# A change to a kernel

A Trainium2 kernel in raw Bass. Each change is traced through the code before it is run; then its result is given, and at the end why.

## The inputs

From the reference program:

~~~python
D_MODEL = 1024
BATCH = 1
SEQ = 1024
DEPTH = 1
DEC_BATCH = 8
DEC_SEQ = 1
PAST_LEN = 2048
PAGE_SIZE = 128
HEAD_DIM = 64
A_HEADS = 8
KV_HEADS = 2
GROUP = A_HEADS // KV_HEADS
CMP_STRIDE = 16
CMP_LEN = 2 * CMP_STRIDE
SEL_BLOCK = 64
N_SELECT = 16
WINDOW = 512
Q_BLOCK = 128
ATTN_SCALE = HEAD_DIM ** -0.5
B_HEADS = 8
B_DK = 128
B_DV = 64
HGRN_CHUNK = 32
D_FF = 4 * D_MODEL
DEEPNORM_ALPHA = (2.0 * DEPTH) ** 0.25
DEEPNORM_BETA = (8.0 * DEPTH) ** -0.25
LN_EPS = 1e-5
NEG = -1e30
FORCE = 1e6
Q_A = A_HEADS * HEAD_DIM
KV_A = 2 * KV_HEADS * HEAD_DIM
GATE_A = 3 * A_HEADS
Q_B = B_HEADS * B_DK
F_B = B_HEADS * B_DK
I_B = B_HEADS * B_DV
G_B = B_HEADS * B_DV
MERGE = 2 * D_MODEL
SPLITS = (Q_A, KV_A, KV_A, KV_A, GATE_A, Q_B, F_B, I_B, G_B, MERGE)
D_IN = Q_A + 3 * KV_A + GATE_A + Q_B + F_B + I_B + G_B + MERGE
kernel_name = 'nsa_hgrn2_deepnorm_hybrid_step'
~~~

The reference program's inputs, by name, type and shape:

~~~text
x_prompt: float32 [1, 1024, 1024]
x_sample: float32 [8, 1, 1024]
cache_cmp_kv: float32 [1, 160, 128, 2, 2, 64]
cache_sel_kv: float32 [1, 160, 128, 2, 2, 64]
cache_win_kv: float32 [1, 8, 512, 2, 2, 64]
state_hgrn: float32 [1, 8, 8, 128, 64]
page_table: int32 [8, 16]
w_in: float32 [1, 1024, 6424]
cmp_w: float32 [1, 2, 32, 64, 64]
cmp_pos: float32 [1, 2, 32, 64]
hgrn_lb_logits: float32 [2, 1024]
hgrn_norm_g: float32 [1, 64]
w_br_a: float32 [1, 512, 1024]
w_br_b: float32 [1, 512, 1024]
w_out: float32 [1, 1024, 1024]
ln1_g: float32 [1, 1024]
ln1_b: float32 [1, 1024]
w_up: float32 [1, 1024, 4096]
w_down: float32 [1, 4096, 1024]
ln2_g: float32 [1, 1024]
ln2_b: float32 [1, 1024]
~~~

## The kernel

This version passes the check below. Parts that the changes do not touch are left out, as marked.

~~~python
from contextlib import ExitStack
import numpy as np
import concourse.bass as bass
from concourse import mybir
F32 = mybir.dt.float32
F32R = mybir.dt.float32r
BF16 = mybir.dt.bfloat16
I32 = mybir.dt.int32
U32 = mybir.dt.uint32
ALU = mybir.AluOpType
ACT = mybir.ActivationFunctionType
AX = mybir.AxisListType
P = 128
D = 1024
KD = D // P
SEQ = 1024
NQ = SEQ // P
NB = 8
T = SEQ + NB
HD = 64
# ... lines 21 to 23 left out
STRIDE = 16
NCMP_P = SEQ // STRIDE
NCMP_S = PAST // STRIDE
CMP_LEN = 32
WINDOW = 512
# ... lines 29 to 32 left out
DV = 64
CH = 32
# ... lines 35 to 40 left out
NROW = NB * 8
# ... lines 42 to 60 left out
    row = np.arange(NROW)
# ... lines 62 to 73 left out
    at, out = 0, []
# ... lines 75 to 79 left out
def positions():
    end = STRIDE * np.arange(NCMP_P) + CMP_LEN - 1
    return np.concatenate([np.arange(SEQ), end, end]).astype(np.float32)[None, :]
RANK_C, RANK_J = 8, 5
RANK_TABLE = {}
def block_order():
    p, row = np.arange(P), np.arange(NROW)
# ... lines 87 to 98 left out
    at, out = 0, []
# ... lines 100 to 105 left out
def decode_biases():
    slope = 2.0 ** -(np.arange(NROW) % 8 + 1.0)
    l, c = np.arange(STRIDE), np.arange(NCMP_S)
    sel = slope[:, None, None] * (STRIDE * c[None, None, :] + l[None, :, None] - PAST)
    wpos = PAST - WINDOW + 4 * np.arange(P)[None, None, :] + np.arange(4)[None, :, None]
    win = np.where(PAST - wpos < WINDOW, slope[:, None, None] * (wpos - PAST), NEG)
    cmp = np.where(c < NCMP_S - 1, slope[:, None] * (STRIDE * c + CMP_LEN - 1 - PAST), NEG)
    zero = np.zeros((NROW, 1))
    return np.concatenate([sel.reshape(NROW, -1), zero, win.reshape(NROW, -1), zero, cmp], axis=1).astype(np.float32)
class Steps:
    def __init__(self, eng, sem):
        self.eng, self.sem, self.n = eng, sem, 0
    def __call__(self, ins):
        ins.then_inc(self.sem, 1)
        self.n += 1
        self.eng.wait_ge(self.sem, self.n)
def hybrid_step(nc, x_p, x_s, c_cmp, c_sel, c_win, state, table, w_in, cmp_w, cmp_pos, lb_logits, norm_g,
                w_br_a, w_br_b, w_out, ln1_g, ln1_b, w_up, w_down, ln2_g, ln2_b, consts, kpos, dbias, before_d,
                y_p, y_s_out, cmp_p, sel_p, win_p, hg_p, cmp_s, sel_s, win_s, hg_s):
    with ExitStack() as ctx:
# ... lines 126 to 132 left out
        def const(name, rows=P):
            at, n = CONSTS[name]
            return K[0:rows, at:at + n]
        ident = const("ident")
        at, n = CONSTS["cmpmask"]
# ... lines 138 to 148 left out
        WR = 4
# ... lines 150 to 154 left out
        PS = ctx.enter_context(nc.psum_tensor("PS", [P, 8, 512], F32))
        xh_kept = nc.dram_tensor("x_high_kept", [P, KD * T], F32).ap().rearrange("p (k t) -> p k t", k=KD)
        vd_kept = nc.dram_tensor("v_decode_kept", [NB, HG * DV], F32).ap()
# ... lines 158 to 161 left out
        def view(at, *dims, rows=P):
            n = int(np.prod(dims))
            assert at + n <= ARENA, (at, n)
            v = arena[0:rows, at:at + n]
            names = "abcd"[:len(dims)]
            if len(dims) > 1:
                v = v.rearrange(f"p ({' '.join(names)}) -> p {' '.join(names)}",
                                **{names[i]: dims[i] for i in range(1, len(dims))})
            return v
        o = 0
        gates = view(o, NQ + 1, 24); o += (NQ + 1) * 24
        cw2 = view(o, 2, 8, P); o += 2 * 8 * P
        cpos = view(o, 2, 16); o += 32
        cb = view(o, 2, rows=HD); o += 2
        small = view(o, 64); o += 64
        kvd = view(o, 768, rows=NB); o += 768
# ... lines 178 to 183 left out
        tabi = view(o, NB, rows=PAGES).bitcast(I32); o += NB
        tabf = view(o, NB, rows=PAGES); o += NB
        o_kept = o = (o + 7) // 8 * 8
        hA = view(o, 10, T); o += 10 * T
# ... lines 188 to 190 left out
        PT = [view(o + 1024 * i, 2, 512) for i in range(3)]; o += 3 * 1024
        o = o_x + KD * T + 2 * KD * P
        o_cw = o
        cw64 = view(o, 2, STRIDE, P)
        xs = view(o, 3, D)
        o += 2 * STRIDE * P
        o_kc = o; o += 8 * NCMP_P
        kvV = view(o, NQ, 256); o += NQ * 256
        stage = view(o, 2, 512); o += 2 * 512
        assert o + 2 * HD <= ARENA
        vcN = view(o, 2, HD)
        poscmp = arena[64:65, o:o + 2 * NCMP_P]
# ... lines 203 to 209 stand in the diff
        xhA = rounded("x_high_att", arena_at, o_x, KD, T)
        xl = rounded("x_low", xT_at, 0, KD, T)
        whA = rounded("w_high_att", arena_at, o_x + KD * T, 2, KD, P)
        wl = rounded("w_low", wring_at, 0, WR, KD, P)
        kw_at = [[o_cw + SEQ, o_k1 + SEQ], [o_kept + 9 * T, o_x + 2 * SEQ + 5 * 1024]]
        kc_at = [[o_kc + 2 * NCMP_P * (2 * low + g) for g in range(2)] for low in range(2)]
        kw = [[rounded(("k_high_window", "k_low_window")[low] + str(g), arena_at, kw_at[low][g], kc_at[low][g] + 2 * NCMP_P - kw_at[low][g])
               for g in range(2)] for low in range(2)]
        k1 = [[rounded(f"k_high_twice{g}", arena_at, (o_cw, o_k1)[g], SEQ), kw[0][g][:, 0:SEQ]] for g in range(2)]
        k2 = [[rounded(f"k_low{g}", arena_at, o_kept + (7, 6)[g] * T, SEQ) for g in range(2)], [kw[1][g][:, 0:SEQ] for g in range(2)]]
        kc1, kc2 = [[kw[low][g][:, kc_at[low][g] - kw_at[low][g]:kc_at[low][g] - kw_at[low][g] + 2 * NCMP_P] for g in range(2)]
# ... lines 221 to 226 left out
        q2 = [rounded(f"q_high{two}", arena_at, o_kept + (5 - two) * T, SEQ) for two in range(2)]
# ... lines 228 to 239 left out
        cp_ps, cp_act, cp_dve = sem("cmp_parts_ready"), sem("cmp_copied_and_k_high"), sem("cmp_steps_dve")
# ... lines 241 to 252 left out
        units = [(wv, C_QA + P * i, P, hA[:, i, :], ACT.Copy) for i in range(4, 10)]
        units += [(wv, C_GLA, 24, hG, ACT.Sigmoid)]
        units += [(wv, C_QA + P * i, P, hA[:, i, :], ACT.Copy) for i in range(4)]
# ... lines 256 to 267 left out
        def blocks(j):
# ... lines 269 to 272 left out
            return [(1, P * b, P, P * (b - lo)) for b in range(lo, i + 1)] + [(2, 0, NCMP_P, P * (i + 1 - lo))]
# ... lines 274 to 293 left out
        def pad(j):
            c0 = 512 * first_bank(j) + blocks(j)[-1][3] + NCMP_P
            return range(c0, c0 + P - NCMP_P)
# ... lines 297 to 322 left out
        o = o_kept
        raw = view(o, 2, 8 * 256); o += 2 * 8 * 256
        raww = view(o - 4096, NB, 4, P)
        raw_seventh = view(o_kept + 8 * T, 1024)
# ... lines 327 to 333 left out
        P_win = view(o, NWIN, rows=NROW); o += NWIN
        P_cmp = view(o, NCMP_S, rows=NROW); o += NCMP_S
        P_sel = view(o, NSEL, rows=NROW)
        o += NSEL
        cmpbias = view(o, NCMP_S, rows=NROW); o += NCMP_S
# ... lines 339 to 417 left out
        at, n = CONSTS["causal"][0], NB * DV
# ... lines 419 to 553 left out
        NG = F_FF // (2 * P)
        NS = NG - 2
# ... lines 556 to 591 left out
        U_M = len(units)
# ... lines 593 to 627 left out
        def unit_done(n):
            if n < U_M:
                return u_ps, 3 * (n + 1)
            if n < U_U:
                i, part = (n - U_M) // 3, (n - U_M) % 3
# ... lines 633 to 659 left out
        def _(sp):
# ... lines 661 to 778 left out
            for g in range(NG):
# ... lines 780 to 789 left out
                rows = w_down[0, 2 * P * g:2 * P * (g + 1), :]
                if g < NS:
                    sp.dma_start(wd_raw.rearrange("p (j h) n -> p j (h n)", j=2), rows.rearrange("(j p) c -> p j c", p=P)
                                 ).then_inc(wd_in[g % 2], 16)
                else:
                    sp.dma_start(wdn[:, g % 2], rows.rearrange("(j p) c -> p j c", p=P)).then_inc(wd_in[g % 2], 16)
# ... lines 796 to 804 left out
            for half in range(2):
                sp.wait_ge(y_s, len(SHARED) + half + 1)
                cols = slice(512 * half, 512 * (half + 1))
# ... lines 808 to 824 left out
        def split_high(act, n, dst):
            m = units[n][2]
            act.wait_ge(w_in_s[n % WR], 32 * (n // WR + 1))
            act.activation(dst[:, :, 0:m], wring[:, n % WR, :, 0:m], ACT.Copy).then_inc(wh_act, 1)
        def split_low(dve, n, q, high):
            m = units[n][2]
            dve.wait_ge(wh_act, q + 1)
            dve.tensor_tensor(wl[:, n % WR, :, 0:m], wring[:, n % WR, :, 0:m], high[:, :, 0:m].bitcast(F32), ALU.subtract
                              ).then_inc(wl_dve, 1)
        def unit_matmuls(pe, n):
# ... lines 835 to 850 left out
            for ci, (c0, cn) in enumerate(CHUNKS):
# ... lines 852 to 854 left out
                if n < NU_ATT:
                    mm = split_product(pe, unit_out(x, m, cn), [whA[:, n % 2, k, 0:m] for k in range(KD)],
# ... lines 857 to 866 left out
        def _(pe):
            pe.wait_ge(c_in, 16)
            def turn_x(t):
                n = toks(t)
                pe.wait_ge(x_in[t % 3], 16 * (t // 3 + 1))
                for half in range(2):
                    if t >= 2:
                        pe.wait_ge(xt_dve, 2 * (t - 2) + half + 1)
                    for j in range(4):
                        k = 4 * half + j
                        mm = pe.transpose(PS[:, 4 + 2 * (t % 2) + half, P * j:P * j + n], xs[0:n, t % 3, P * k:P * (k + 1)],
                                          ident[0:n, 0:n])
                    mm.then_inc(xt_ps, 1)
            def first_unit(ci, half):
                c0, cn = CHUNKS[ci]
                tiles = range(4 * half, 4 * half + 4)
                mm = split_product(pe, unit_out(ci, P, cn), [whA[:, 0, k, :] for k in tiles], [wl[:, 0, k, :] for k in tiles],
# ... lines 884 to 895 left out
            turn_x(6)
            pe.wait_ge(xt_dve, 2 * 6)
            first_unit(1, 0)
            turn_x(7)
            turn_x(8)
            first_unit(1, 1)
            pe.wait_ge(xt_dve, 2 * (NQ + 1))
            first_unit(2, 0)
            first_unit(2, 1)
            def page_rows():
                pe.wait_ge(tab_dve, 1)
                pe.matmul(PS[:, 7, 0:NB], const("pagespread", PAGES), tabf, start=True, stop=True).then_inc(ix_ps, 1)
# ... lines 908 to 926 stand in the diff
                pe.wait_ge(ix_s, 2)
                for g in range(2):
                    mm = pe.transpose(PS[0:NCMP_P, 7, HD * g:HD * (g + 1)], cmpK[:, 2 + g, :], ident[0:HD, 0:HD])
                mm.then_inc(cp_ps, 1)
            def kv_turn(t):
                n = toks(t)
                if t == 0:
                    pe.wait_ge(cp_dve, 4)
                    pe.wait_ge(u_act, 3 * 7)
                if t >= 2:
                    pe.wait_ge(kt_dve, 5 * (t - 1))
                bank = 4 + 2 * (t % 2)
                for j in range(6):
                    mm = pe.transpose(PS[0:n, bank + j // 4, P * (j % 4):P * (j % 4 + 1)],
                                      hA[:, 4 + j, P * t:P * t + n], ident)
                    if j == 3:
                        mm.then_inc(kt_ps, 1)
# ... lines 944 to 955 stand in the diff
                        kv_turn(t)
            pe.wait_ge(kt_dve, 5 * NQ + 3)
            def scores(j):
                h, i, wc = job(j)
                if j % 16 == 0:
                    pe.wait_ge(q_s, 4 * (j // 16 + 1))
                    pe.wait_ge(q_row, 4 * (j // 16 + 1))
                if j % 64 == 0:
                    pe.wait_ge(ka_act, (2, 6)[h // 4])
                    pe.wait_ge(ka_dve, (4, 20)[h // 4])
                    pe.wait_ge(ka_pool, (2, 5)[h // 4])
                if j < 3:
# ... lines 968 to 970 left out
                if j == 2:
                    pe.wait_ge(cp_act, 2)
# ... lines 973 to 991 left out
                for br, g, k0, n, col in spans:
# ... lines 993 to 996 left out
                    for c, m in mine:
                        mm = pe.matmul(PS[:, first_bank(j) + c // 512, c % 512:c % 512 + P], mask("ident"), m, start=False,
                                       stop=True, skip_group_check=True)
                if joined:
                    out = PS[:, first_bank(j) + at // 512, at % 512:at % 512 + 2 * P].rearrange("p (b n) -> p b n", b=2)
                    pe.matmul(out, qa, window_and_compressed(0, g, k_last), start=True, stop=False, skip_group_check=True)
                    pe.matmul(out, qb, window_and_compressed(1, g, k_last), start=False, stop=True, skip_group_check=True)
                    pe.matmul(out[:, 0, :], mask("ident"), mask("causal"), start=False, stop=True, skip_group_check=True)
                if wc:
                    col = blocks(j)[-1][3]
                    cmp = PS[:, first_bank(j) + col // 512, col % 512:col % 512 + NCMP_P]
                    if not joined:
                        pe.matmul(cmp, qa, kc1[g][:, 0:NCMP_P], start=True, stop=False)
                        pe.matmul(cmp, qb, kc2[g][0:65, 0:NCMP_P], start=False, stop=True)
                    mm = pe.matmul(cmp, mask("ident"), mask("cmpmask", i, NCMP_P), start=False, stop=True,
                                   skip_group_check=True)
                mm.then_inc(ss_ps, 1)
            def turn(j, gi):
# ... lines 1015 to 1024 left out
                for b, (br, k0, n, col) in enumerate(groups(j)[gi]):
                    mm = pe.transpose(PS[:, 4 + turned % 2, P * b:P * (b + 1)], probs(j, col, P), ident)
                mm.then_inc(t_ps, 1)
            def pv(n):
# ... lines 1029 to 1035 left out
                for b, (br, k0, r, col) in enumerate(bl):
# ... lines 1037 to 1041 left out
                    for two in range(2):
                        c = P * ((br + 1) % 3)
                        mm = pe.matmul(PS[HD * two:HD * (two + 1), 6 + i % 2, c:c + P], v,
                                       PT[(2 * n + two) % 3][:, b // 4, P * (b % 4):P * (b % 4 + 1)],
                                       start=(wc == 0 and b == 0), stop=(br == 2 or b == len(bl) - 1 - wc),
                                       skip_group_check=True)
                mm.then_inc(pv_ps, 1)
            def turn_parts(n):
                pe.wait_ge(o_act, 2 * n + 1)
                for a in range(3):
                    mm = pe.transpose(PS[:, 6 + n % 2, P * a:P * (a + 1)], out_parts(n)[:, P * a:P * (a + 1)], ident)
                mm.then_inc(ot_ps, 1)
            def turn_sum(n):
                pe.wait_ge(os_dve, 2 * n + 2)
                pe.transpose(PS[:, 6 + n % 2, 3 * P:4 * P], out_sum(n), ident).then_inc(ot_ps, 1)
# ... lines 1057 to 1075 left out
            def window_turn(b):
# ... lines 1077 to 1080 left out
                for a in range(4):
                    mm = pe.transpose(PS[:, 4 + b % 2, P * a:P * (a + 1)], window_raw(b)[:, 256 * a:256 * a + P], ident)
# ... lines 1083 to 1125 left out
            def cmp_v_turn(b):
                pe.wait_ge(kv_d, b + 1)
                pe.transpose(PS[:, 4 + 2 * (b % 2), 256:384], vct[:, b % 2, :], ident).then_inc(vc_ps, 1)
# ... lines 1129 to 1159 left out
            for m in range(16):
# ... lines 1161 to 1174 left out
                if m in (7, 8):
                    pe.wait_ge(rank_s, 1)
                    blocked = mask16[:, :, :, :].rearrange("p c j f -> p (c j f)")[:, 0:4 * (NBLK_S - 1)]
                    for s in range(2):
                        mm = pe.matmul(PS[NROW * s:NROW * (s + 1), 2 + (m - 7), :], spread16[:, :],
                                       blocked.unsqueeze(1).to_broadcast([P, 4, P]), start=False, stop=(m == 7),
                                       skip_group_check=True)
                    mm.then_inc(rk_ps, 1)
                if m == 10:
# ... lines 1184 to 1188 left out
                    pe.transpose(PS[0:NB, 7, 0:NROW], pnew[:, 1, :], ident[0:NROW, 0:NROW]).then_inc(tw_ps, 1)
# ... lines 1190 to 1200 left out
            pe.transpose(PS[0:NB, 7, NROW:2 * NROW], pnew[:, 0, :], ident[0:NROW, 0:NROW]).then_inc(ts_ps, 1)
# ... lines 1202 to 1212 left out
            for i, step in enumerate(order):
# ... lines 1214 to 1222 left out
                for q in range(2):
                    for c in range(4):
                        w, v = decode_v(4 * q + c, step)
                        mm = pe.matmul(PS[32 * c:32 * c + 8, 5 + q, 0:P], w, v, start=(i == 0), stop=(i == 22),
                                       skip_group_check=True)
# ... lines 1228 to 1267 left out
            def state_out(h):
                pe.wait_ge(sd_pool, 3 * (h + 1))
                for b in range(NB):
                    mm = pe.matmul(decode_out(h), qz[:, h, b, :], sth[:, b, :], start=(b == 0), stop=(b == NB - 1),
                                   skip_group_check=True)
                mm.then_inc(dg_ps, 1)
            def out_inner(h, t):
# ... lines 1275 to 1277 left out
                for j in range(4):
                    rows = slice(CH * j, CH * (j + 1))
                    pe.matmul(PS[rows, 3 + wstep(h, 8) % 5, DV * t:DV * (t + 1)], atm[rows, t, :], vt[rows, t, DV * h:DV * (h + 1)],
                              start=(t == 0), stop=False, skip_group_check=True)
            def out_states(h, t):
                if t == 0:
                    pe.wait_ge(s_s, NCH * (h + 1) - 1)
                for j in range(4):
                    c = 4 * t + j
                    if c:
                        mm = pe.matmul(PS[CH * j:CH * (j + 1), 3 + wstep(h, 8) % 5, DV * t:DV * (t + 1)],
                                       qT[:, h % 2, CH * c:CH * (c + 1)], Sb[:, c - 1, :], start=False, stop=True,
                                       skip_group_check=True)
# ... lines 1291 to 1319 left out
            for h in range(HG):
# ... lines 1321 to 1337 left out
                for t in range(NQ):
                    for j in range(4):
                        rows = slice(CH * j, CH * (j + 1))
# ... lines 1341 to 1441 left out
            for p, t in enumerate(LN_ORDER):
# ... lines 1443 to 1461 left out
                elif p == 1:
# ... lines 1463 to 1466 left out
                    for k in (0, 2, 7):
                        for c in range(2 if k == 7 else 4):
                            j, half = c // 2, c % 2
                            mm = pe.matmul(PS[32 * c:32 * c + NB, 2, :], mT[:, k + j, at],
                                           wo[:, k + j, 512 * half:512 * (half + 1)], start=(k == 0 and c > 0),
                                           stop=(k == (2 if j else 7)), skip_group_check=True)
# ... lines 1473 to 1504 left out
            def down_decode(g):
                pe.wait_ge(wd_in[g % 2], 16 * (g // 2 + 1))
                pe.wait_ge(sqd_dve, 2 * (g + 1))
                for c in range(4):
                    j, half = c // 2, c % 2
                    rows = wd_raw[:, c, :] if g < NS else wdn[:, g % 2, j, 512 * half:512 * (half + 1)]
                    mm = pe.matmul(PS[32 * c:32 * c + NB, 4, :], ud[:, g % 2, j, :], rows,
                                   start=(g == 0), stop=(g == NG - 1), skip_group_check=True)
                mm.then_inc(dd_ps, 1)
            def down(g, p):
                pe.wait_ge(ul_dve, MIXED + 4 * g + p + 1)
                for m, (a, b, first) in enumerate(PRODUCTS):
# ... lines 1517 to 1521 left out
                    for i, (h, w) in enumerate(((hp_high[p][:, a - 1, :], wp_high[:, b, :]), (hp_high[p][:, a - 1, :], part_low(b)),
                                                (hp_low[p][:, a, :], wp_high[:, b, :]))):
                        mm = pe.matmul(PS[:, 5 + d % 3, :], h, w, start=(first and i == 0), stop=(i == 2), skip_group_check=True)
                    mm.then_inc(dn_ps, 1)
            def down_last():
                for e, (t, gs) in enumerate(LAST):
                    tk = slice(P * t, P * t + P)
# ... lines 1529 to 1531 left out
                    for half in range(2):
                        d, cols = last_sum(e, half), slice(512 * half, 512 * (half + 1))
# ... lines 1534 to 1549 left out
        def _(act):
            for t in range(NQ + 1):
                n = toks(t)
                if t == 3:
                    split_high(act, 0, whA[:, 0])
                for half in range(2):
                    act.wait_ge(xt_ps, 2 * t + half + 1)
                    act.activation(xhA[:, 4 * half:4 * half + 4, P * t:P * t + n],
                                   PS[:, 4 + 2 * (t % 2) + half, :].rearrange("p (j n) -> p j n", j=4)[:, :, 0:n], ACT.Copy
                                   ).then_inc(xt_act, 1)
            split_high(act, 1, whA[:, 1])
# ... lines 1561 to 1566 left out
            def stage_q(n, parts=range(4)):
                cols = slice(512 * (n % 2), 512 * (n % 2 + 1))
                for p in parts:
                    two = p // 2
                    if n >= 2 and p == 0:
                        act.wait_ge(ss_ps, 16 * (n - 1))
                    q = hA[HD * two:HD * (two + 1), n // 2, cols]
                    dst = q2[two][0:HD, cols] if p % 2 else q1[two][HD * two:HD * (two + 1), cols]
                    act.activation(dst, q, ACT.Copy, scale=HD ** -0.5).then_inc(q_s, 1)
            def stage_k(g, br, cols):
                act.activation(k1[g][br][0:HD, cols], hA[HD * g:HD * (g + 1), 6 + 2 * br, cols], ACT.Copy
                               ).then_inc(ka_act, 1)
            for n in range(NU_ATT):
                if 1 <= n < NU_ATT - 1:
                    act.wait_ge(u_ps, 3 * n)
                    split_high(act, n + 1, whA[:, (n + 1) % 2])
# ... lines 1583 to 1594 stand in the diff
                    ins.then_inc(cp_act, 1)
                if n == 6:
                    act.wait_ge(cp_ps, 2)
                    act.wait_ge(u_act, 3 * 5)
                    for br in range(2):
                        stage_k(0, br, slice(0, SEQ))
                if n == 9:
                    act.wait_ge(kc_dve, 2)
                    act.wait_ge(cp_ps, 3)
                if n == NU_ATT - 1:
                    act.wait_ge(kt_ps, 2 * (NQ + 1))
                    stage_q(0)
                    stage_q(1)
                    act.activation(small[:, 63:64], ident[:, 0:1], ACT.Exp)
                    act.wait_ge(ka_pool, 3)
                unit_copy(n)
            def exp(j):
# ... lines 1612 to 1624 left out
                else:
                    n = P * min(i + 1, 5)
                    for w, (c0, cn) in enumerate(((0, n), (n, NCMP_P))):
                        act.activation(probs(j, c0, cn), sc[:, c0:c0 + cn], ACT.Exp, bias=small[:, 16 * (j % 4) + w:16 * (j % 4) + w + 1],
                                       accum_out=sums(j // 4)[:, 4 * (1 - w) + two:4 * (1 - w) + two + 1]).then_inc(e_act, 1)
            def parts(n):
# ... lines 1631 to 1634 left out
                act.activation(out_parts(n), PS[:, 6 + n % 2, 0:3 * P], ACT.Copy).then_inc(o_act, 1)
            def out(n):
                pair, i = n // NQ, n % NQ
                act.wait_ge(ot_ps, 2 * n + 2)
                act.activation(aT[:, pair, P * i:P * (i + 1)], PS[:, 6 + i % 2, 3 * P:4 * P], ACT.Copy).then_inc(o_act, 1)
# ... lines 1640 to 1642 left out
            for j in range(NJ):
# ... lines 1644 to 1649 left out
                act.activation(PT[j % 3][:, 0, 0:n], PS[:, 4 + first_group[j] % 2, 0:n], ACT.Copy).then_inc(t_act, 1)
# ... lines 1651 to 1654 left out
                if j in K_HIGH_JOBS:
                    p = K_HIGH_JOBS.index(j)
                    stage_k(1, p // 2, slice(512 * (p % 2), 512 * (p % 2 + 1)))
# ... lines 1658 to 1661 left out
            def part1(b):
# ... lines 1663 to 1665 left out
                act.activation(tmp1, PS[HD:P, 4 + 2 * (b % 2):6 + 2 * (b % 2), 0:256].rearrange(
                    "p c (g n) -> p c g n", g=2), ACT.Copy).then_inc(kv_a, 1)
            for b in range(NB):
# ... lines 1669 to 1671 left out
                act.activation(ktd[:, b % 2, :], PS[:, 4 + b % 2, :], ACT.Copy).then_inc(d_act, 1)
                if b == 1:
                    out(NOUT - 1)
            for n in range(16):
# ... lines 1676 to 1678 left out
                for s in range(2):
# ... lines 1680 to 1682 left out
                    for g in range(2):
                        act.activation(xt_of(n, 0, s, g), PS[HD * g:HD * (g + 1), s, :].rearrange("p (q n) -> p q n", q=4),
                                       ACT.Copy).then_inc(cx_act, 1)
# ... lines 1686 to 1688 left out
            for m in range(16):
# ... lines 1690 to 1693 left out
                act.activation(ksel[m % 2][:, 0, :], PS[:, 4, :], ACT.Copy).then_inc(d_act, 1)
                if m in BOTH_ACT:
                    act.wait_ge(d_ps, D_SEL + 2 * m + 2)
                    act.activation(ksel[m % 2][:, 1, :], PS[:, 5, :], ACT.Copy).then_inc(d_act, 1)
# ... lines 1698 to 1705 left out
            act.activation(ptdv[:, 8:16, :], PS[:, 4, :].rearrange("p (a n) -> p a n", a=8), ACT.Copy).then_inc(ts_act, 1)
# ... lines 1707 to 1802 left out
            def inputs_high(ci):
                for x in range(4):
                    act.activation(part_high(x, ci), part_of((aM, rT), x, ci), ACT.Copy).then_inc(wh_act, 1)
            def branch_weights_high(i):
# ... lines 1807 to 1809 left out
                for ab in range(2):
                    ins = act.activation(wbr_high[ab][:, :, :], wring[:, n % WR, 4 * ab:4 * ab + 4, :], ACT.Copy)
                ins.then_inc(wh_act, 1)
# ... lines 1813 to 1816 left out
            for s in range(3, NM):
# ... lines 1818 to 1824 left out
                if s == NM - 4:
                    act.wait_ge(wo_in[1], 16)
                    for k in range(4, 7):
                        act.activation(out_high(k), wo[:, k], ACT.Copy).then_inc(wh_act, 1)
# ... lines 1829 to 1831 left out
            def mix_high(p):
                act.activation(xl[mixed(p)], mT[mixed(p)], ACT.Copy).then_inc(uh_act, 1)
# ... lines 1834 to 1839 left out
            for k in range(4):
                act.activation(out_high(k), wo[:, k], ACT.Copy).then_inc(wh_act, 1)
            act.wait_ge(g_ps, products_done(NM - 1))
            act.activation(out_high(7), wo[:, 7], ACT.Copy).then_inc(wh_act, 1)
# ... lines 1844 to 1858 left out
            def x1_high(p):
                t = LN_ORDER[p]
                n = toks(t)
                for half in range(2):
                    act.wait_ge(xt1_ps, 2 * p + half + 1)
                    act.activation(x1h[:, 4 * half:4 * half + 4, P * t:P * t + n],
                                   PS[:, 4 + 2 * (p % 2) + half, :].rearrange("p (j n) -> p j n", j=4)[:, :, 0:n], ACT.Copy
# ... lines 1866 to 1876 left out
            def parts_high(g, p):
                act.wait_ge(l2_g, 4 * (4 * g + p + 1))
                act.activation(hp_high[p][:, :, :], hp_raw[p][:, 1:8, :], ACT.Copy).then_inc(uh_act, 1)
            def quarters_high(g):
# ... lines 1881 to 1883 left out
                act.activation(wp_high[:, 0:3, :], wd_raw[:, 1:4, :], ACT.Copy).then_inc(wdh_act, 1)
            def sums_high(g, two):
                act.wait_ge(y_g, 4 * g + 2 * (two + 1))
                act.activation(wp_high[:, 3 + 2 * two:5 + 2 * two, :], ws_raw[:, 2 * two:2 * two + 2, :], ACT.Copy).then_inc(wdh_act, 1)
# ... lines 1888 to 1890 left out
            def hidden_high(i):
# ... lines 1892 to 1894 left out
                act.activation(high[:, i % 2, 0:SEQ], raw[:, i % 2, 0:SEQ], ACT.Copy).then_inc(uh_act, 1)
# ... lines 1896 to 1923 left out
            act.activation(wdh[:, :, :], wdn[:, NS % 2], ACT.Copy).then_inc(wdh_act, 1)
# ... lines 1925 to 1927 left out
            for j in range(2):
                ins = act.activation(wdhL[j][:, :], wdn[:, (NG - 1) % 2, j], ACT.Copy)
            ins.then_inc(wdh_act, 1)
# ... lines 1931 to 1934 left out
            for p, t in enumerate(LN2_ORDER):
# ... lines 1936 to 1939 left out
                if p < NQ:
                    act.activation(rstd2[0:n, t, 2:3], mv2[0:n, t, 0:1], ACT.Copy, scale=-1.0).then_inc(ln_r, 1)
                    act.wait_ge(ln_r, at + 2)
                    act.wait_ge(l2_f, p + 1)
                    act.activation(rstd2[0:n, t, 2:3], rstd2[0:n, t, 2:3], ACT.Copy, scale=rstd2[0:n, t, 1:2]).then_inc(ln_r, 1)
# ... lines 1945 to 1951 left out
        def _(dve):
            for t in range(NQ + 1):
                n = toks(t)
                if t == 3:
                    split_low(dve, 0, 0, whA[:, 0])
                for half in range(2):
                    dve.wait_ge(xt_act, 2 * t + half + 1)
                    s = (slice(None), slice(4 * half, 4 * half + 4), slice(P * t, P * t + n))
                    dve.tensor_tensor(xl[s], PS[:, 4 + 2 * (t % 2) + half, :].rearrange("p (j n) -> p j n", j=4)[:, :, 0:n],
                                      xhA[s].bitcast(F32), ALU.subtract).then_inc(xt_dve, 1)
            split_low(dve, 1, 1, whA[:, 1])
            split_low(dve, 2, 2, whA[:, 0])
            dve.wait_ge(pos_in, 4 * 16)
            dve.tensor_copy(tabf, tabi).then_inc(tab_dve, 1)
            split_low(dve, 3, 3, whA[:, 1])
            dve.wait_ge(ix_ps, 1)
            for half in range(2):
                dve.tensor_scalar(idx[:, half, :], PS[:, 7, 0:NB], 16.0, const("half")[:, half:half + 1],
# ... lines 1970 to 1989 stand in the diff
                ins = dve.tensor_copy(kc1[g][HD:P].rearrange("p (b n) -> p b n", b=2), cmpK[:, g:g + 2, :])
            ins.then_inc(kc_dve, 1)
            dve.wait_ge(cp_act, 2)
            for g in range(2):
                ins = dve.tensor_tensor(kc2[g][0:HD].rearrange("p (b n) -> p b n", b=2), cmpK[:, g:g + 2, :],
                                        kc1[g][0:HD].rearrange("p (b n) -> p b n", b=2).bitcast(F32), ALU.subtract)
            ins.then_inc(kc_dve, 1)
            def kv_copy(t):
                n = toks(t)
                one, two = PS[0:n, 4 + 2 * (t % 2), :], PS[0:n, 5 + 2 * (t % 2), :]
                dve.wait_ge(kt_ps, 2 * t + 1)
                if t < NQ:
# ... lines 2002 to 2013 left out
            split_low(dve, 7, 7, whA[:, 1])
            for n in range(8, NU_ATT):
                split_low(dve, n, n, whA[:, n % 2])
                for t in range(3 * (n - 8), 3 * (n - 7)):
                    kv_copy(t)
            def low_k_first():
                for br in range(2):
                    k = hA[0:HD, 6 + 2 * br, 0:SEQ]
# ... lines 2022 to 2026 left out
            def low_k_second(p):
                br, cols = p // 8, slice(256 * (p // 2 % 4), 256 * (p // 2 % 4 + 1))
                k = hA[HD:P, 6 + 2 * br, cols]
# ... lines 2030 to 2035 left out
            def slope_row(n, parts=range(4)):
                cols = slice(512 * (n % 2), 512 * (n % 2 + 1))
                for p in parts:
                    two = p // 2
                    if p % 2 == 0:
                        if n >= 2 and p == 0:
                            dve.wait_ge(ss_ps, 16 * (n - 1))
                        dve.tensor_scalar(q2[two][64:65, cols], const("fresh")[64:65, cols], 0.0, 2.0 ** -(2 * (n // 2) + two + 1),
                                          ALU.mult, ALU.add).then_inc(q_row, 1)
                    else:
                        dve.wait_ge(q_s, 4 * n + 2 * two + 1)
                        at, to = slice(HD * two, HD * (two + 1)), slice(HD * (1 - two), HD * (2 - two))
                        dve.scalar_tensor_tensor(out=q1[two][to, cols], in0=hA[at, n // 2, cols], scalar=HD ** -0.5,
# ... lines 2049 to 2052 left out
            dve.memset(vcN[NCMP_P:P], 0.0)
# ... lines 2054 to 2057 left out
            def mark(ins):
                ins.then_inc(dch, 1)
                steps.n += 1
            ds = Steps(dve, dst2)
            def decode_queries(p):
# ... lines 2063 to 2065 left out
                elif p <= 8:
                    h = p - 1
                    g = h // 4
                    dve.tensor_scalar(qf[HD * g:HD * (g + 1), h:h + 72 * (NB - 1) + 1:72],
                                      hA[HD * (h % 2):HD * (h % 2 + 1), h // 2, SEQ:T], HD ** -0.5, None, ALU.mult)
                elif p == 9:
                    dve.tensor_copy(knew[:, 0, :], hA[:, 6, SEQ:T])
                elif p == 10:
                    steps(dve.tensor_copy(knew[:, 1, :], hA[:, 8, SEQ:T]))
                else:
                    steps(dve.tensor_copy(qall.rearrange("p (b h) -> p b h", b=NB), qrows))
            def maxima(j):
# ... lines 2078 to 2084 left out
                if wc:
                    c0 = blocks(j)[-1][3]
                    ins = dve.tensor_reduce(nm[:, 1:2], sc[:, c0:c0 + NCMP_P], AX.X, ALU.max, negate=True)
                    if i == 0:
                        steps(ins)
                        steps(dve.tensor_scalar(nm[:, 1:2], nm[:, 1:2], 1e29, None, ALU.min))
                    else:
                        mark(ins)
# ... lines 2093 to 2102 left out
            def scaled_sum(n):
# ... lines 2104 to 2108 left out
                dve.tensor_reduce(out_sum(n), out_parts(n).rearrange("p (br c) -> p c br", br=3), AX.X, ALU.add
# ... lines 2110 to 2141 left out
            dve.tensor_reduce(dsm[:, 16:18], pnew, AX.X, ALU.add).then_inc(nw_dve, 1)
# ... lines 2143 to 2161 left out
            def blocks_of(b):
# ... lines 2163 to 2165 left out
                for c in range(2):
                    for g in range(2):
                        dst = kcd[:, b, :] if c == 0 else vct[:, b % 2, :]
                        ins = dve.scalar_tensor_tensor(
# ... lines 2170 to 2172 left out
                ins.then_inc(kv_d, 1)
# ... lines 2174 to 2218 left out
            def rank():
                ds(dve.tensor_tensor(rk2, rk2, ranking("before").rearrange("p (j b) -> p j b", j=RANK_J), ALU.mult))
# ... lines 2221 to 2223 left out
                for c in range(RANK_C):
                    ins = dve.tensor_scalar(mask16[:, c, :, :], mask5.unsqueeze(2).to_broadcast([P, RANK_J, 4]),
                                            mine[:, c:c + 1], None, ALU.mult)
                ins.then_inc(rank_s, 1)
# ... lines 2228 to 2230 left out
            def add_scores(half):
# ... lines 2232 to 2234 left out
                for s in range(2):
                    cols = P_sel[:, 1024 * half + 512 * s:1024 * half + 512 * (s + 1)]
                    ins = dve.tensor_tensor(cols, cols, PS[NROW * s:NROW * (s + 1), 2 + half, :], ALU.add)
# ... lines 2238 to 2337 left out
            def prepare(h):
# ... lines 2339 to 2349 left out
                dve.tensor_tensor_scan(lcb, const("fresh"), lfb, 0.0, ALU.mult, ALU.add).then_inc(hs, 1)
# ... lines 2351 to 2359 left out
            def out_squares(h):
# ... lines 2361 to 2365 left out
                dve.tensor_reduce(hsm[:, 0:8], sqb, AX.X, ALU.add).then_inc(lb_s, 1)
# ... lines 2367 to 2375 left out
            for h in range(HG):
# ... lines 2377 to 2390 left out
                for c in range(NCH):
# ... lines 2392 to 2395 left out
                    if c == 0:
                        ins = dve.tensor_copy(Sb[:, 0, :], Ub[:, 0, :])
                    else:
                        ins = dve.scalar_tensor_tensor(out=Sb[:, c, :], in0=Sb[:, c - 1, :], scalar=dec[:, c:c + 1],
                                                       in1=Ub[:, c, :], op0=ALU.mult, op1=ALU.add)
                    ins.then_inc(s_s, 1)
# ... lines 2402 to 2425 left out
            for j in range(4):
                ins = dve.scalar_tensor_tensor(out=rT[:, j, SEQ:T], in0=PS[:, 2, 480 + NB * j:480 + NB * (j + 1)],
# ... lines 2428 to 2444 left out
            def branches_whole(ci):
                dve.wait_ge(g_ps, products_done(3 * SPLIT_UNITS[-1] + 2))
                for x in range(4):
                    dve.tensor_tensor(part_of((aM, rT), x, ci), part_of((am_low, rt_low), x, ci).bitcast(F32),
                                      part_high(x, ci).bitcast(F32), ALU.add).then_inc(am_whole, 1)
            def branch_weights_low(i):
                n = U_M + 3 * i + 2
                dve.wait_ge(wh_act, branch_split(i) + 1)
                for ab in range(2):
                    tiles = slice(4 * ab, 4 * ab + 4)
                    ins = dve.tensor_tensor(wl[:, n % WR, tiles, :], wring[:, n % WR, tiles, :], wbr_high[ab][:, :, :].bitcast(F32),
                                            ALU.subtract)
                ins.then_inc(wl_dve, 1)
            for s in range(NM):
# ... lines 2459 to 2480 left out
                dve.tensor_tensor(mT[:, i, c0:c0 + cn], gate_value(s, 0), gate_value(s, 1), ALU.add).then_inc(m_dve2, 1)
# ... lines 2482 to 2512 left out
            for p, t in enumerate(LN_ORDER):
# ... lines 2514 to 2518 left out
                if t < NQ:
                    dve.scalar_tensor_tensor(out=x1[:, t, :], in0=xr[:, p % 2, :], scalar=ALPHA,
                                             in1=PS[:, 2 * (p % 2):2 * (p % 2) + 2, :].rearrange("p a n -> p (a n)"),
                                             op0=ALU.mult, op1=ALU.add).then_inc(f_dve, 1)
                else:
# ... lines 2524 to 2531 left out
                    dve.tensor_tensor(y, y, PS[0:NB, 2 * (p % 2) + 1, :], ALU.add).then_inc(f_dve, 1)
# ... lines 2533 to 2595 left out
            def scale_shared(p):
                dve.wait_ge(ln_r, norm_start(p) + 5)
                lc(dve.tensor_tensor(shared_half(p), shared_half(p), lng[:, 0, 512:D], ALU.mult))
                dve.tensor_tensor(x1[:, LN2_ORDER[p], 512:D], shared_half(p), lng[:, 1, 512:D], ALU.add).then_inc(y_s, 1)
            def add_down(d, t, half, earlier):
# ... lines 2601 to 2604 left out
                dve.tensor_tensor(y, y, PS[:, 5 + d % 3, :], ALU.add).then_inc(dn_dve, 1)
            def add_product(g, p, m):
# ... lines 2607 to 2614 left out
                if m == 6:
                    y = x1[:, t, :].rearrange("p (h n) -> p h n", h=2)
                    ins = dve.tensor_tensor(y, y, sums.unsqueeze(1).to_broadcast([P, 2, 512]), ALU.add)
                else:
                    y = x1[:, t, 512 * half:512 * (half + 1)]
                    ins = dve.tensor_tensor(y, y, sums, ALU.subtract if m == 4 else ALU.add)
                ins.then_inc(dn_dve, 1)
# ... lines 2622 to 2635 left out
            def last_weights_low():
                dve.wait_ge(wdh_act, 3 * NS + 2)
                dve.wait_ge(dn_ps, product(NS, 0, 0))
                for j in range(2):
                    ins = dve.tensor_tensor(down_low(NG - 1, j), wdn[:, (NG - 1) % 2, j], wdhL[j][:, :].bitcast(F32), ALU.subtract)
                ins.then_inc(wdl_dve, 1)
# ... lines 2642 to 2723 left out
            for half in range(2):
                y = x1[:, NQ - 1, 512 * half:512 * (half + 1)]
                dve.scalar_tensor_tensor(out=y, in0=y, scalar=rstd2[:, NQ - 1, 1:2], in1=lng[:, 1, 512 * half:512 * (half + 1)],
                                         op0=ALU.mult, op1=ALU.add).then_inc(y_s, 1)
        @block.gpsimd
        def _(pool):
            def store(t):
                rows = slice(P * t, P * (t + 1))
# ... lines 2732 to 2736 left out
                if t >= NQ // 2:
                    rows = slice(P * t - WINDOW, P * (t + 1) - WINDOW)
# ... lines 2739 to 2746 left out
            for g in range(2):
                ins = pool.tensor_copy(kc2[g][64:65, :], poscmp)
            ins.then_inc(ka_pool, 1)
# ... lines 2750 to 2811 left out
            def load_state(h):
                pool.dma_start(sth, state[0, :, h].rearrange("b k v -> k b v")).then_inc(st_in, 16)
                for half in range(2):
                    rows = vd_kept[4 * half:4 * (half + 1), DV * h:DV * (h + 1)].unsqueeze(0).to_broadcast([P, 4, DV])
                    pool.dma_start(vdh[half], rows).then_inc(st_in, 16)
# ... lines 2817 to 2820 left out
            for h in range(HG):
# ... lines 2822 to 2829 left out
                for half in range(2):
                    s = sth[:, 4 * half:4 * (half + 1), :]
                    pool.tensor_tensor(s, s, vdh[half], ALU.add).then_inc(sd_pool, 1)
# ... lines 2833 to 2842 left out
            def hidden_sums(g, p):
# ... lines 2844 to 2846 left out
                pool.tensor_tensor(h[:, 4, :], h[:, 0, :], h[:, 2, :], ALU.add).then_inc(l2_g, 1)
# ... lines 2848 to 2856 left out
            for p, t in enumerate(LN2_ORDER[:NQ]):
# ... lines 2858 to 2862 left out
                pool.tensor_tensor(y, y, lng[0:toks(t), 1, cols], ALU.add).then_inc(y_g, 1)
# ... lines 2864 to 2885 left out
~~~

## The check

Each version is built for the chip and then run in the instruction-level simulator with its race detector on. The run must end, and the outputs must be finite and agree with the reference within bounds. A version can fail by a data race, a semaphore race, a deadlock, NaN or inf, wrong values, a read of memory that it has not written, or a refusal by the build. The simulator fills memory that was never written with NaN and refuses most reads of bytes that still belong to an earlier tile.

## Change 1, to the kernel above

~~~diff
--- before.py
+++ after.py
@@ -203,7 +203,7 @@
         o += 2 * HD
         hG = view(o_kept + 3 * T, T, rows=24)
         posrow = arena[64:65, o_kept + 3 * T:o_kept + 3 * T + SEQ]
-        cmpT = view(o_kept + 2 * T, 4, NCMP_P, rows=HD)
+        cmpN = view(o_kept + 2 * T, 2, P)
         cmpK = view(o_kept + 2 * T + 4 * NCMP_P, 4, NCMP_P, rows=HD)
         def probs(j, c0, n):
             return pr[:, 512 * first_bank(j) + c0:512 * first_bank(j) + c0 + n]
@@ -908,19 +908,27 @@
             def cmp_parts():
                 pe.wait_ge(cw_in, 16 * 16)
                 pe.wait_ge(u_act, 3 * 2)
+                for l in range(STRIDE):
+                    for c in range(2):
+                        for g in range(2):
+                            mm = pe.matmul(PS[NCMP_P * c:NCMP_P * (c + 1), 4 + g, 0:P],
+                                           hA[HD * g:HD * (g + 1), 4 + c, l:SEQ:STRIDE], cw64[HD * g:HD * (g + 1), c, l, :],
+                                           start=(l == 0), stop=(l == STRIDE - 1), skip_group_check=True)
+                mm.then_inc(cp_ps, 1)
+            def cmp_turn_and_bias():
+                pe.wait_ge(cp_act, 1)
                 for c in range(2):
-                    for l in range(STRIDE):
-                        for g in range(2):
-                            mm = pe.matmul(PS[:, 4 + g, c * NCMP_P:(c + 1) * NCMP_P],
-                                           cw64[HD * g:HD * (g + 1), c, l, :],
-                                           hA[HD * g:HD * (g + 1), 4 + c, l:SEQ:STRIDE],
-                                           start=(l == 0), stop=(l == STRIDE - 1))
-                mm.then_inc(cp_ps, 1)
-            def cmp_bias():
-                for c in range(2):
-                    for q in range(16):
-                        mm = pe.matmul(PS[0:HD, 6, c:c + 1], cw2[:, c, q % 8, HD * (q // 8):HD * (q // 8 + 1)],
-                                       cpos[:, c, q:q + 1], start=(q == 0), stop=(q == 15))
+                    rows = slice(NCMP_P * c, NCMP_P * (c + 1))
+                    for g in range(2):
+                        out = PS[0:HD, 4, NCMP_P * (2 * c + g):NCMP_P * (2 * c + g + 1) - 1]
+                        for part in range(2):
+                            first = NCMP_P * c + part
+                            pe.matmul(out, cmpN[rows, g, HD * part:HD * (part + 1)], ident[rows, first:first + NCMP_P - 1],
+                                      start=(part == 0), stop=(part == 1), skip_group_check=True)
+                for q in range(16):
+                    for c in range(2):
+                        mm = pe.matmul(PS[HD * c:HD * (c + 1), 6, 0:1], cw2[:, c, q % 8, HD * (q // 8):HD * (q // 8 + 1)],
+                                       cpos[:, c, q:q + 1], start=(q == 0), stop=(q == 15), skip_group_check=True)
                 mm.then_inc(cp_ps, 1)
             def cmp_value_turn():
                 pe.wait_ge(cp_dve, 3)
@@ -944,12 +952,12 @@
                 pe.transpose(PS[0:n, bank + 1, 256:280], hG[0:24, P * t:P * t + n], ident[0:24, 0:24]).then_inc(kt_ps, 1)
             for n in range(1, NU_ATT):
                 unit_matmuls(pe, n)
-                if n == 2:
+                if n == 3:
                     page_rows()
                     cmp_parts()
-                if n == 3:
-                    cmp_bias()
                 if n == 4:
+                    cmp_turn_and_bias()
+                if n == 5:
                     cmp_value_turn()
                 if 7 <= n < 10:
                     for t in range(3 * (n - 7), 3 * (n - 6)):
@@ -1583,12 +1591,10 @@
                 if n == 2:
                     act.wait_ge(pos_in, 4 * 16)
                     act.activation(masks[:, :], K[:, 0:masks.shape[1]], ACT.Copy).then_inc(mk_act, 1)
-                if n == 3:
+                if n == 4:
                     act.wait_ge(cp_ps, 1)
-                    act.activation(cmpT.rearrange("p (c g) n -> p g c n", c=2),
-                                   PS[HD:P, 4:6, 0:2 * NCMP_P].rearrange("p g (c n) -> p g c n", c=2), ACT.Copy
-                                   ).then_inc(cp_act, 1)
-                if n == 5:
+                    act.activation(cmpN, PS[:, 4:6, 0:P], ACT.Copy).then_inc(cp_act, 1)
+                if n == 6:
                     act.wait_ge(cp_dve, 3)
                     for g in range(2):
                         ins = act.activation(kc1[g][0:HD].rearrange("p (b n) -> p b n", b=2), cmpK[:, g:g + 2, :], ACT.Copy)
@@ -1970,20 +1976,20 @@
                                   ALU.mult, ALU.add).then_inc(ix_s, 1)
             for n in range(4, 6):
                 split_low(dve, n, n, whA[:, n % 2])
+            split_low(dve, 6, 6, whA[:, 0])
             cps = Steps(dve, cp_dve)
             dve.wait_ge(cp_act, 1)
             dve.wait_ge(cp_ps, 2)
-            cps(dve.tensor_copy(cb[:, 0:2], PS[0:HD, 6, 0:2]))
+            dve.tensor_copy(cb[:, 0:1], PS[0:HD, 6, 0:1])
+            cps(dve.tensor_copy(cb[:, 1:2], PS[HD:P, 6, 0:1]))
             cps(dve.memset(cmpK[:, :, :], 0.0))
             for c in range(2):
                 s = slice(2 * c, 2 * c + 2)
-                ins = dve.scalar_tensor_tensor(
-                    out=cmpK[:, s, 0:NCMP_P - 1],
-                    in0=PS[0:HD, 4:6, c * NCMP_P:(c + 1) * NCMP_P - 1],
-                    scalar=cb[0:HD, c:c + 1], in1=cmpT[:, s, 1:NCMP_P], op0=ALU.add, op1=ALU.add)
+                ins = dve.tensor_scalar(cmpK[:, s, 0:NCMP_P - 1],
+                                        PS[0:HD, 4, 0:4 * NCMP_P].rearrange("p (s n) -> p s n", s=4)[:, s, 0:NCMP_P - 1],
+                                        cb[0:HD, c:c + 1], None, ALU.add)
                 if c:
                     cps(ins)
-            split_low(dve, 6, 6, whA[:, 0])
             dve.wait_ge(cp_ps, 3)
             cps(dve.tensor_copy(vcN[0:NCMP_P], PS[0:NCMP_P, 7, 0:P].rearrange("p (g e) -> p g e", g=2)))
             for g in range(2):
~~~

### Trace

1. Diff, hunk by hunk.
 - Arena: `cmpT` (64 rows, 4×64) becomes `cmpN` (128 rows, 2×128), the same 256 columns at `o_kept + 2T`.
 - PE: `cmp_parts` swaps operands and writes `PS[64c:64c+64, 4+g, 0:128]`. New `cmp_turn_and_bias` waits `cp_act` 1, writes `PS[0:64, 4, ...]` from `cmpN` and `ident`, then the bias in bank 6 on two partition halves.
 - PE schedule: `page_rows`/`cmp_parts` move from n=2 to 3, the bias from 3 to 4, the value turn from 4 to 5.
 - ACT: the copy moves from n=3 to 4, the `kc1` copies from 5 to 6.
 - DVE: `split_low(6)` goes ahead of the compression steps. `cb` takes two copies, and `tensor_scalar` replaces the two-input add.

2. Arena bytes. `hA` starts at `o_kept`, so `cmpN` lies in `hA[:, 2, 0:256]` and `cmpK` in columns 256 to 511 of that block. Is that block live? Unit order is 4..9, then hG, then 0..3, so `hA[:,2]` is written by unit 9. At n=9 ACT waits `kc_dve` 2 and `cp_ps` 3 before `unit_copy(9)`. `cp_ps` 3 follows the PE reads of `cmpN`, which `cp_ps` 2 covers. Rows 64..127 are newly used; `posrow` and `hG` sit at `o_kept + 3T`, outside. No printed line puts anything else in those rows at that time.

3. `cmp_parts` numbers. Stationary is `hA[64g:64g+64, 4+c, l:1024:16]`, K=64 by M=64; moving is `cw64[64g.., c, l, :]`, 64 by 128. The output is 64 block rows by 128 columns, 512 bytes of a bank. Trip l=0 starts four groups: (c,g) uses quadrants 2c, 2c+1 of bank 4+g, so the four zero regions are disjoint. The Trainium skill's PSUM page says a start clears the bank only over the written quadrants, so interleaving c inside l is safe through l=15. Row tile g has its own bank. Both operands are F32, and a stepped stationary operand keeps its partitions in dim 0.

4. Is the data there? `u_act` 6 covers units 0 and 1, which write blocks 4 and 5; `cw_in` 256 covers `cw64` and the bias operands. Banks 4..7 were freed by `xt_dve` 2·(NQ+1).

5. ACT copy at n=4: `PS[:, 4:6, 0:P]` is 128×2×128, equal to `cmpN`. All 128 partitions were written, c=0 the lower half and c=1 the upper. `cp_ps` 1 orders it.

6. The turn. For (c, g): stationary `cmpN[64c.., g, 64part..]`, moving `ident[64c.., 64c+part : 64c+part+63]`. Output[e,n] is `cmpN[64c+n+part, g, 64part+e]`. Part 0 gives first half at block n; part 1 adds second half at n+1, n=0..62. For c=1, part=1 the ident columns are 65..127, in bounds. That equals the old sum of `PS[0:64, n]` and `cmpT[n+1]`. Slots are columns 0, 64 for c=0 and 128, 192 for c=1, each 63 wide. Every start clears bits of finished groups only, and data stays.

7. Bank 4 is overwritten there: can ACT still be reading? `pe.wait_ge(cp_act, 1)` closes it for both banks.

8. Row tiles in the turn. c=0 uses input rows 0..63, c=1 rows 64..127, and both write bank 4, partitions 0..63, back to back. The skill warns that writes from different row tiles into one bank and quadrant can collide on silicon, and software must keep them apart. Nothing waits between (c=0, g=1, part 1) and (c=1, g=0, part 0). On the chip this is a real exposure. All of it is one engine's queue, however, and the skill also has matmuls start and end in program order; the columns differ, so no value depends on the overlap. Whether the simulator's detector flags pairs within PE is not stated. This stays open as a risk.

9. Bias. `PS[64c:64c+64, 6, 0:1]`, K=128, accumulating q=0..15 with c interleaved; zero regions are quadrants 0-1 and 2-3. `cp_ps` reaches 2 after both groups, since matmuls complete in order.

10. DVE. `cb[:, 0:1]` from partitions 0..63 and `cb[:, 1:2]` from 64..127 to 0..63: 64 partitions, one PSUM input, legal. The first copy carries no increment. Could `cb[:,0:1]` be read stale? Its reader comes after the second copy and the memset, each waited with `Steps`; the skill finds one intervening DVE op enough. `tensor_scalar` reads `PS[0:64, 4, 0:256]` as s,n with n<63; slot s=2c+g matches step 6, and shape 64×2×63 matches `cmpK[:, s, 0:63]`. Column 63 of each slot is unwritten by the turn and unread; `cmpK` column 63 is zeroed by the memset.

11. `cp_dve` count: second cb copy 1, memset 2, c=1 sum 3, `vcN` copy 4. The thresholds 3 and 4 elsewhere still match. `cp_act`: 1 at n=4, 2 at n=6. `cp_ps`: 1, 2, 3, as before.

12. Deadlock by hand. DVE: split 3, wait `ix_ps` 1. PE gives it after unit 3, which needs only split 3. Then splits 4 and 5; split 6 needs `wh_act` 7, from ACT at n=5 after `u_ps` 15 (units 0..4). Unit 4 needs split 4. PE after unit 4 waits `cp_act` 1, from ACT at n=4, which needs `u_ps` 12 and `cp_ps` 1, both given after unit 3. Unit 5 needs split 5, done. The value turn waits `cp_dve` 3: DVE needs split 6, hence ACT n=5, hence unit 4 only. ACT n=6 needs `u_ps` 18 and `cp_dve` 3, both reachable. DVE then waits `cp_act` 2, given before `unit_copy(6)`. Unit 6 has split 6 already, and unit 7's split follows. No cycle appears. The inner waits of `unit_matmuls` are left out.

13. Old waits and reuse. `stage_k` at n=6 writes `k1[0]` over `cw64`; its `cp_ps` 2 follows the last `cw64` read. `kv_turn(0)` at n=7 writes banks 4 and 5 after `cp_dve` 4, past all DVE reads; bank 5's only reader, ACT, was waited through `cp_act` 1. Bank 6 for t=1 is covered too. `page_rows` and the value turn share bank 7; `ix_s` 2 still separates them.

14. Weighing. Values, counts and orders agree at every printed line. The riskiest new access is the PE rewrite of bank 4 beneath ACT's read, closed by `pe.wait_ge(cp_act, 1)`; the row-tile pair of step 8 is the residual doubt. The forecast is that it passes.

Verdict before the run: it passes the check (chance of passing: 77 in 100).

### Result

The version failed with a data race.

~~~text
PsumBankConflict: PSUM bank conflict (core 0): PE WRITE(PS) and the earlier PE WRITE(PS) both use PSUM bank 4, partitions 0-31, and nothing orders them: the earlier instruction is PE instruction #501 and engine PE is only synchronized with PE instructions through #425. PSUM collision: two Tensor Engine matmuls from different row tiles (stationary operands at SBUF partitions 0 and 64, tiling mode 64x64) write the same PSUM bank quadrant (partitions 0-63 and 0-63) without ordering. The PE array runs different row tiles of one tiling mode concurrently; on trn2 this is NRT error 1004 (PSUM_COLLISION) at 4 or more fp32 columns per matmul and silently wrong sums at 1-2 columns.
Prior Instruction I-1142 :  PE Matmult out=[dt.float32@PS_set+2112:[[4096, 64], [1, 63]]] in=[dt.float32@consts_sb_set+1:[[3428, 64], [1, 63]], dt.float32@arena_set+6016:[[32328, 64], [1, 64]]] start_tensor_calc=False stop_tensor_calc=True tile_size=(64, 64) tile_position=(0, 0) 
Current Instruction I-1143 :  PE Matmult out=[dt.float32@PS_set+2176:[[4096, 64], [1, 63]]] in=[dt.float32@consts_sb_set+219456:[[3428, 64], [1, 63]], dt.float32@arena_set+2074816:[[32328, 64], [1, 64]]] start_tensor_calc=True stop_tensor_calc=False tile_size=(64, 64) tile_position=(64, 0) 
~~~

## Trying a fix

Step 8 located this pair: I-1142 is c=0, g=1, part 1 at bank 4 column 64, and I-1143 is c=1, g=0, part 0 at column 128. Giving each c its own bank, `4 + c`, separates the row tiles; bank 5 is already released by `cp_act` 1.

~~~diff
--- before.py
+++ after.py
@@ -921,5 +921,5 @@
                     rows = slice(NCMP_P * c, NCMP_P * (c + 1))
                     for g in range(2):
-                        out = PS[0:HD, 4, NCMP_P * (2 * c + g):NCMP_P * (2 * c + g + 1) - 1]
+                        out = PS[0:HD, 4 + c, NCMP_P * g:NCMP_P * (g + 1) - 1]
                         for part in range(2):
                             first = NCMP_P * c + part
@@ -1987,5 +1987,5 @@
                 s = slice(2 * c, 2 * c + 2)
                 ins = dve.tensor_scalar(cmpK[:, s, 0:NCMP_P - 1],
-                                        PS[0:HD, 4, 0:4 * NCMP_P].rearrange("p (s n) -> p s n", s=4)[:, s, 0:NCMP_P - 1],
+                                        PS[0:HD, 4 + c, 0:2 * NCMP_P].rearrange("p (s n) -> p s n", s=2)[:, :, 0:NCMP_P - 1],
                                         cb[0:HD, c:c + 1], None, ALU.add)
                 if c:
~~~

Row tile 0 now writes only bank 4 and row tile 64 only bank 5 in the turn. The DVE reads follow with two slots per bank, the same 64x2x63 shape. `kv_turn(0)` waits `cp_dve` 4, past both reads, and no count changes. The bias stays in bank 6 with full-height operands. The remaining risk is a later fault in the moved schedule or the wider `cmpN` that the first message hid. Chance of passing: 88 in 100.

The patched version passed the check.

The run confirms that with one bank per row tile the turn is clean, and that the moved schedule and `cmpN` hide no second fault in the simulator; the patched version was not run on a chip. The patch cures the fault. It adds no wait and keeps the whole change; its price is that the sums now occupy bank 5 as well until DVE reads them. The two hunks were tested only together. No other printed place needs mending.

## Why change 1 failed

The deciding rule is on the PSUM page of the Trainium skill: different row tiles may not access one PSUM bank at the same time, and software must order them. Before the change, the only compression matmuls with K of 64 over both partition halves were those of `cmp_parts`, where row tile g wrote bank `4 + g`; the sum of the two halves was left to DVE.

A chip would be harmed too: the outputs are 63 fp32 columns wide, and that page measured error 1004 at 4 or more.

The trace in hindsight. Step 8 found the exact pair and then left it "open as a risk". It leaned on "one engine's queue" and on matmuls that "start and end in program order". That order does not keep two row tiles from streaming at once: the skill's matmul page has them start about 4 ns apart. Nor does "the columns differ, so no value depends on the overlap" hold up: the PSUM page measured two row tiles in one bank and quadrant as error 1004 at widths of 4 columns or more, and as silently wrong sums at 1 or 2. The check runs a race detector and fails a data race, so step 14 should have ranked this unordered pair as the likeliest failure, ahead of the rewrite of bank 4 under ACT's read, which `pe.wait_ge(cp_act, 1)` does close.

The printed code already showed the safe form: in `cmp_parts` row tile g writes bank `4 + g`, and step 3 itself noted "Row tile g has its own bank." The patched version gives the turn the same form.

Step 10 rested the first `cb` copy on one intervening DVE op; the second copy and the memset both carry `Steps` waits, and the patched version passed with those lines unchanged.

To carry over. When a change makes matmuls run in different row tiles (here K of 64 at rows 0 and 64), check that no two row tiles of one tiling mode write the same PSUM bank and 32-partition quadrant without a wait or an explicit drain between them. A bank for each row tile is the simple form; order on the PE queue is not enough.
